# A change to a kernel

A Trainium2 kernel in Tile for eight cores. Each change is traced through the code before it is run; then its result is given, and at the end why.

## The inputs

From the reference program:

~~~python
D_MODEL = 1024
BATCH = 1
SEQ = 2048
DEPTH = 1
EXPAND = 2
D_MIX = EXPAND * D_MODEL
D_CONV = D_MIX // 2
D_LRU = D_MIX - D_CONV
N_CONV_HEADS = 8
N_LRU_HEADS = 16
LRU_HEAD_DIM = D_LRU // N_LRU_HEADS
SHORT_CONV_WIDTH = 3
LRU_CONV_WIDTH = 4
RG_LRU_C = 8.0
RMS_EPS = 1e-6
IN_COLS = 4 * D_CONV + 2 * D_LRU
kernel_name = "hymba_shortconv_rglru_hybrid"
_drawn_inputs = setup_float32
def setup_float32(seed: int = 0) -> dict:
    key = jax.random.key(0)
    ks = jax.random.split(key, 16)
    f32 = jnp.float32
    x = jax.random.normal(ks[0], (BATCH, SEQ, D_MODEL), f32)
    ln_g = 1.0 + 0.02 * jax.random.normal(ks[1], (D_MODEL,), f32)
    w_in = jax.random.normal(ks[2], (D_MODEL, IN_COLS), f32) * D_MODEL ** -0.5
    conv_w = jax.random.normal(ks[3], (SHORT_CONV_WIDTH, D_CONV), f32) * SHORT_CONV_WIDTH ** -0.5
    lru_conv_w = jax.random.normal(ks[4], (LRU_CONV_WIDTH, D_LRU), f32) * LRU_CONV_WIDTH ** -0.5
    lru_conv_b = 0.02 * jax.random.normal(ks[5], (D_LRU,), f32)
    w_a = jax.random.normal(ks[6], (N_LRU_HEADS, LRU_HEAD_DIM, LRU_HEAD_DIM), f32) * LRU_HEAD_DIM ** -0.5
    b_a = 0.02 * jax.random.normal(ks[7], (D_LRU,), f32)
    w_i = jax.random.normal(ks[8], (N_LRU_HEADS, LRU_HEAD_DIM, LRU_HEAD_DIM), f32) * LRU_HEAD_DIM ** -0.5
    b_i = 0.02 * jax.random.normal(ks[9], (D_LRU,), f32)
    a_init = jax.random.uniform(ks[10], (D_LRU,), f32, minval=0.9, maxval=0.999)
    lam = jnp.log(a_init) - jnp.log1p(-a_init)
    conv_out_g = 1.0 + 0.02 * jax.random.normal(ks[11], (D_CONV,), f32)
    lru_out_g = 1.0 + 0.02 * jax.random.normal(ks[12], (D_LRU,), f32)
    w_out = jax.random.normal(ks[13], (D_MIX, D_MODEL), f32) * D_MIX ** -0.5
    final_g = 1.0 + 0.02 * jax.random.normal(ks[14], (D_MODEL,), f32)
    return {"x": x, "ln_g": ln_g, "w_in": w_in, "conv_w": conv_w,
            "lru_conv_w": lru_conv_w, "lru_conv_b": lru_conv_b,
            "w_a": w_a, "b_a": b_a, "w_i": w_i, "b_i": b_i, "lam": lam,
            "conv_out_g": conv_out_g, "lru_out_g": lru_out_g,
            "w_out": w_out, "final_g": final_g}
def setup_float32(seed=0):
    import zlib
    import numpy as np
    out = dict(_drawn_inputs(seed))
    spreads = {}
    factors = {'ln_g': 2.87,
     'b_a': 8.0,
     'b_i': 8.0,
     'conv_out_g': 32.34,
     'lru_out_g': 32.691,
     'final_g': 8.26,
     'lru_conv_b': 3.058}
    for name, (base, spread) in spreads.items():
        noise = np.random.default_rng([zlib.crc32(name.encode()), seed]).standard_normal(out[name].shape)
        drawn = base * np.exp(spread * noise) if base else spread * noise
        out[name] = __import__('jax').numpy.asarray(drawn.astype(out[name].dtype))
    for name, factor in factors.items():
        out[name] = (out[name] * factor).astype(out[name].dtype)
    return out
def setup_inputs():
    return {k: jnp.asarray(v).astype(jnp.bfloat16) for k, v in setup_float32(0).items()}
~~~

## The kernel

This version passes the check below.

~~~python
from contextlib import ExitStack
import ml_dtypes
import numpy as np
import concourse.bass as bass
from concourse import mybir
from concourse.masks import make_identity
from concourse.libnrt import PhysicalAddress, get_dma_mask_from_physical, logical_to_physical_core_id
ACT = mybir.ActivationFunctionType
ALU = mybir.AluOpType
AX = mybir.AxisListType
BF = mybir.dt.bfloat16
F32 = mybir.dt.float32
NLE = "natural_log_exp_and_others"
SILU = "silu_and_others"
ALL8 = [list(range(8))]
def input_shard_spec():
    return {"x": (None, ("core_a", "core_b", "hbm"), None)}
def constants():
    ca = np.zeros((128, 384), np.float32)
    ca[:, :128] = np.eye(128)
    ca[:, 128:256] = 1.0 / 128
    for h in range(2):
        ca[h * 64:h * 64 + 64, 256 + h * 64:320 + h * 64] = 1.0 / 64
    ct = np.zeros((8, 32), np.float32)
    for r in range(8):
        for i in range(8):
            ct[r, i] = 1.0 if (0 < i < r) else 0.0
            ct[r, 8 + i] = 0.0 if (i < r or i == 0) else 1.0
            ct[r, 16 + i] = 1.0 if i < r else 0.0
            ct[r, 24 + i] = 1.0 if i == r - 1 else 0.0
    return ca.astype(ml_dtypes.bfloat16), ct
def kernel(tc, ins, outs):
    nc = tc.nc
    pe, dve, act, pl, sp = nc.tensor, nc.vector, nc.scalar, nc.gpsimd, nc.sync
    ca, ct = constants()
    ca_d = nc.inline_tensor(ca, name="const_a")
    ct_d = nc.inline_tensor(ct, name="const_t")
    x2 = ins["x"].rearrange("b s d -> (b s) d")
    out2 = outs[0].rearrange("b s d -> (b s) d")
    w_in, w_out = ins["w_in"], ins["w_out"]
    with ExitStack() as st:
        E = mybir.EngineType
        st.enter_context(tc.manual_schedule(engines={E.PE, E.Activation, E.Pool, E.SP}))
        P = st.enter_context(tc.sbuf_pool(name="P", bufs=1))
        R = st.enter_context(tc.sbuf_pool(name="R", bufs=2))
        PS = st.enter_context(tc.psum_pool(name="PS", bufs=6))
        PG = st.enter_context(tc.psum_pool(name="PG", bufs=2))
        def T(name, shape, dt=BF, tag=None):
            return P.tile(shape, dt, name=name, tag=tag or name)
        def psum(name, dt=F32, n=512):
            return PS.tile([128, n], dt, name=name, tag="ps")
        def psg(name):
            return PG.tile([128, 512], F32, name=name, tag="pg")
        xt = [T(f"x{i}", [128, 1024]) for i in range(2)]
        cat = T("cat", [128, 384])
        lgr = T("lgr", [8, 128])
        rows = T("rows", [104, 128])
        sp.dma_start(out=xt[0][:], in_=x2[0:128, :])
        act.dma_start(out=lgr[:], in_=ins["ln_g"].rearrange("(j p) -> j p", p=128))
        sp.dma_start(out=xt[1][:], in_=x2[128:256, :])
        make_identity(nc, cat[:, 0:128])
        off = {}
        r0 = 0
        for nm, n in (("lam", 8), ("lru_conv_w", 32), ("lru_conv_b", 8), ("b_a", 8), ("b_i", 8), ("conv_w", 24),
                      ("conv_out_g", 8), ("lru_out_g", 8)):
            src = ins[nm]
            src = src.rearrange("k (j p) -> (k j) p", p=128) if len(src.shape) == 2 else src.rearrange("(j p) -> j p", p=128)
            pl.dma_start(out=rows[r0:r0 + n, :], in_=src)
            off[nm] = r0
            r0 += n
        wgc = T("wgc", [128, 4, 8, 256], tag="big0")
        wxl = T("wxl", [128, 4, 8, 256], tag="big1")
        wgl = T("wgl", [128, 4, 8, 256])
        wc1 = T("wc1", [128, 2, 8, 512])
        wcv = [[T(f"wc{q}{i}", [128, 8, 512]) for i in range(2)] if q != 1 else [wc1[:, 0], wc1[:, 1]] for q in range(3)]
        loads = []
        def after(ins, other):
            tc.add_manual_dep(ins.ins, other.ins.name,
                              mybir.DependencyInfo(mybir.DependencyClass.Sync, mybir.DependencyReason.DATA))
        def big_load(out, in_, depth=3):
            ins = sp.dma_start(out=out, in_=in_)
            if len(loads) >= depth:
                after(ins, loads[-depth])
            loads.append(ins)
        def wload(t, col, n, depth=3):
            big_load(t, w_in[:, col:col + n].rearrange("(k p) c -> p k c", p=128), depth)
        for k in (0, 4):
            big_load(wgc[:, 0, k:k + 4], w_in[k * 128:k * 128 + 512, 3072:3328].rearrange("(k p) c -> p k c", p=128))
        for p in range(1, 4):
            wload(wgc[:, p], 3072 + 256 * p, 256)
        pid = sp.partition_id()
        tab = T("tab", [128, 32], F32)
        wload(wxl[:, 0], 4096, 256)
        sp.dma_start(out=tab[:], in_=ct_d[bass.ds(pid, 1), :].squeeze(0).partition_broadcast(128))
        wag = T("wag", [128, 8, 128])
        wig = T("wig", [128, 8, 128])
        zz = T("zz", [128, 512], tag="m1")
        dve.memset(zz[:], 0.0)
        dve.memset(wag[:].bitcast(mybir.dt.uint32), 0)
        dve.memset(wig[:].bitcast(mybir.dt.uint32), 0)
        wload(wxl[:, 1], 4096 + 256, 256, 2)
        for s in range(2):
            for w, t in (("w_a", wag), ("w_i", wig)):
                sp.dma_start(out=t[s * 64:(s + 1) * 64, :, s * 64:(s + 1) * 64],
                             in_=ins[w].rearrange("(j s) d e -> s d j e", s=2)[s])
        for p in range(2, 4):
            wload(wgl[:, p - 2], 5120 + 256 * (p - 2), 256)
            wload(wxl[:, p], 4096 + 256 * p, 256)
        wload(wgl[:, 2], 5120 + 256 * 2, 256)
        wload(wgl[:, 3], 5120 + 256 * 3, 256)
        for i in range(2):
            for q, col in ((1, 1024), (2, 2048), (0, 0)):
                for c in range(2):
                    wload(wcv[q][i][:, :, 256 * c:256 * c + 256], col + 512 * i + 256 * c, 256)
        woa = T("woa", [128, 2, 4, 1024], tag="big0")
        wo = [woa[:, 0], woa[:, 1]] + [T(f"wo{i}", [128, 4, 1024])[:] for i in (2, 3)]
        def wo_load(i):
            for c in range(2):
                r = i * 512 + c * 256
                big_load(wo[i][:, 2 * c:2 * c + 2, :], w_out[r:r + 256, :].rearrange("(k p) d -> p k d", p=128))
        sp.dma_start(out=cat[:, 128:384], in_=ca_d[:, 128:384])
        wo_load(0)
        wo_load(1)
        ident = cat[:, 0:128]
        act.preload_act_table_set(NLE)
        epst = T("epst", [128, 2], F32)
        dve.memset(epst[:, 0:1], 1e-6)
        dve.memset(epst[:, 1:2], 1e-18)
        warm = psg("warm")
        head = st.enter_context(ExitStack())
        head.enter_context(tc.manual_schedule(engines={E.DVE}))
        xT = T("xT", [128, 8, 260])
        xg = T("xg", [128, 8, 256], tag="sq")
        ss = T("ss", [128, 8], F32)
        scr = T("scr", [128, 1024])
        lng = T("lng", [128, 8], F32)
        ones = T("ones", [128, 128])
        dve.memset(ones[:], 1.0)
        dia = T("dia", [128, 2, 2, 128], tag="mu1")
        rbc = T("rbc", [128, 256], F32, tag="y_t")
        def ln_stats(i):
            act.activation(scr[:, 0:512], xt[i][:, 0:512], ACT.Square, scale=1.0 / 32, accum_out=ss[:, 4 * i:4 * i + 1])
            dve.scalar_tensor_tensor(scr[:, 512:1024], xt[i][:, 512:1024], 1.0 / 1024, xt[i][:, 512:1024],
                                     ALU.mult, ALU.mult, accum_out=ss[:, 4 * i + 1:4 * i + 2])
        def ln_eps(i):
            dve.tensor_scalar(ss[:, 4 * i + 1:4 * i + 2], ss[:, 4 * i + 1:4 * i + 2], 1e-6, None, ALU.add)
        def ln_rs(i):
            act.activation(ss[:, 4 * i + 2:4 * i + 3], ss[:, 4 * i:4 * i + 1], ACT.Ln, bias=ss[:, 4 * i + 1:4 * i + 2])
            act.activation(ss[:, 4 * i + 3:4 * i + 4], ss[:, 4 * i + 2:4 * i + 3], ACT.Exp, scale=-0.5)
        def ln_dia(i):
            rs = ss[:, 4 * i + 3:4 * i + 4]
            dve.tensor_scalar(dia[:, i, 0], ident, rs, None, ALU.mult)
            dve.scalar_tensor_tensor(dia[:, i, 1], ident, rs, dia[:, i, 0], ALU.mult, ALU.subtract)
        tps = {}
        def transpose(i):
            tps[i] = [PS.tile([128, 8, 128], BF, name="tp", tag="ps") for _ in range(2)]
            for k in range(8):
                pe.transpose(tps[i][k // 5][:, k, :], xt[i][:, k * 128:(k + 1) * 128], ident)
        def evac(i):
            lo = i * 128
            for k0, k1 in ((0, 3), (3, 5)):
                dve.tensor_tensor(xg[:, k0:k1, lo:lo + 128], tps[i][0][:, k0:k1],
                                  lng[:, k0:k1].unsqueeze(2).to_broadcast([128, k1 - k0, 128]), ALU.mult)
            for k in (5, 6, 7):
                act.activation(xg[:, k, lo:lo + 128], tps[i][1][:, k, :], ACT.Copy, scale=lng[:, k:k + 1])
        def warm_up(n):
            for _ in range(n):
                pe.matmul(warm[:], lhsT=zz[:, 0:128], rhs=zz[:], start=True, stop=True)
        warm_up(5)
        pl0 = psg("pl0")
        pl0b = pl0[:].bitcast(BF)
        pe.transpose(pl0b[:, 0:8], lgr[:], ident[0:8, 0:8])
        dve.tensor_copy(lng[:], pl0b[:, 0:8])
        ln_stats(0)
        transpose(0)
        ln_eps(0)
        evac(0)
        transpose(1)
        warm_up(2)
        evac(1)
        ln_rs(0)
        ln_stats(1)
        ln_eps(1)
        ln_rs(1)
        ln_dia(0)
        ln_dia(1)
        sgc = T("sgc", [128, 8, 256])
        gps = {}
        def g_silu(p, sg):
            act.activation(sg[:, 2 * p:2 * p + 2, :], gps[p][:].rearrange("p (t s) -> p t s", t=2), ACT.Silu)
        def g_mm(w, p, x, ks=range(8), ts=(0, 1)):
            for t in ts:
                for k in ks:
                    pe.matmul(gps[p, t], lhsT=w[:, p, k, t * 128:(t + 1) * 128], rhs=x[:, k], start=(k == 0),
                              stop=(k == 7))
        def g_psum(p):
            gps[p] = psum("gps")
            for t in range(2):
                gps[p, t] = gps[p][:, t * 256:(t + 1) * 256]
        g_psum(0)
        gps["b"] = psum("gpb")
        gps[0, 1] = gps["b"][:, 0:256]
        g_mm(wgc, 0, xg, range(4))
        g_mm(wgc, 0, xg, range(4, 8))
        g_psum(1)
        g_mm(wgc, 1, xg, ts=(0,))
        rbp = psg("rbp")
        for i in range(2):
            for h in range(2):
                pe.matmul(rbp[:, i * 128:(i + 1) * 128], lhsT=ones[:], rhs=dia[:, i, h], start=(h == 0), stop=(h == 1))
        dve.tensor_copy(rbc[:], rbp[:, 0:256])
        hx = T("hx", [128, 8, 4])
        dve.tensor_tensor(hx[:], xg[:, :, 252:256], rbc[:, 252:256].unsqueeze(1).to_broadcast([128, 8, 4]), ALU.mult)
        xn = xT[:, :, 4:260]
        def norm_x(eng, k):
            eng.tensor_tensor(xn[:, k:k + 2], xg[:, k:k + 2], rbc[:].unsqueeze(1).to_broadcast([128, 2, 256]), ALU.mult)
        evh = T("evh", [128, 8, 32])
        with tc.collective(replica_groups=ALL8, shared_outs=[evh[:]], sems=1) as cc:
            inc = cc.remote_dma_broadcast_einops(evh[:], hx[:].rearrange("p k f -> p (k f)"), remote_sem=cc.sems[0],
                                                 repeat="R p f -> S p R f")
            norm_x(pl, 6)
            cc.wait_inc(cc.sems[0], inc, acquire=[evh[:]])
        gpre = [T(f"gpre{p}", [128, 2, 256], F32, tag=f"xn{p}") for p in range(2)]
        pp = psg("pp")
        ppb = pp[:].bitcast(BF)
        pe.transpose(ppb[:, 0:104], rows[:], ident[0:104, 0:104])
        g_mm(wgc, 1, xg, ts=(1,))
        prm = T("prm", [128, 104], F32)
        def pcol(nm, idx):
            return prm[:, off[nm] + idx:off[nm] + idx + 1]
        lam = prm[:, off["lam"]:off["lam"] + 8]
        ls = T("ls", [128, 8, 8], F32)
        L = lambda i: ls[:, i, :]
        s4 = T("s4", [128, 8], F32)
        hba = T("hba", [128, 16], F32)
        norm_x(dve, 0)
        norm_x(dve, 2)
        act.copy(prm[:], ppb[:, 0:104])
        dve.tensor_scalar(L(7), lam, -1.0, None, ALU.mult)
        dve.tensor_tensor(L(0), lam, L(7), ALU.max)
        act.activation(L(1), L(0), ACT.Exp, scale=-1.0)
        norm_x(dve, 4)
        dve.tensor_scalar(L(2), L(1), 1.0, None, ALU.add)
        act.activation(L(3), L(2), ACT.Ln)
        act.preload_act_table_set(SILU)
        for t in range(2):
            dve.tensor_tensor(gpre[0][:, t], gps[0, t], rbc[:], ALU.mult)
        dve.tensor_tensor(gpre[1][:], gps[1][:].rearrange("p (t s) -> p t s", t=2),
                          rbc[:].unsqueeze(1).to_broadcast([128, 2, 256]), ALU.mult)
        dve.tensor_scalar(L(4), L(2), -1.0, None, ALU.add)
        dve.tensor_tensor(L(4), L(1), L(4), ALU.subtract)
        dve.reciprocal(L(5), L(2))
        dve.tensor_tensor(L(4), L(4), L(5), ALU.mult)
        dve.tensor_scalar(L(7), L(7), 0.0, None, ALU.max)
        dve.tensor_tensor(L(4), L(4), L(7), ALU.add)
        dve.tensor_tensor(L(3), L(3), L(4), ALU.add)
        dve.tensor_scalar(s4[:], L(3), -4.0, None, ALU.mult)
        dve.tensor_scalar(hba[:], prm[:, off["b_a"]:off["b_a"] + 16], 0.5, None, ALU.mult)
        for p in range(2):
            act.activation(sgc[:, 2 * p:2 * p + 2, :], gpre[p][:], ACT.Silu)
        for p in range(2, 4):
            g_psum(p)
            g_mm(wgc, p, xn)
            g_silu(p, sgc)
        for j in range(8):
            pl.tensor_scalar(sgc[:, j, :], sgc[:, j, :], pcol("conv_out_g", j), 0.0, ALU.mult, ALU.add)
        htmp = T("htmp", [128, 32, 8])
        dve.tensor_tensor(htmp[:], evh[:].rearrange("p r f -> p f r"),
                          tab[:, 24:32].unsqueeze(1).to_broadcast([128, 32, 8]), ALU.mult)
        with nc.allow_low_precision("one nonzero term"):
            dve.tensor_reduce(xT[:, :, 0:4], htmp[:].rearrange("p (k f) r -> p k f r", f=4), AX.X, ALU.add)
        head.close()
        la = T("la", [128, 8, 256], F32)
        t2 = T("t2", [128, 8, 256], F32)
        iu = T("iu", [128, 8, 256])
        rsum = T("rsum", [128, 8], F32)
        pxs, ubs = {}, {}
        def pe_x(j):
            pxs[j] = psum("px")
            for k in range(8):
                pe.matmul(pxs[j][:, 0:260], lhsT=wxl[:, j // 2, k, (j % 2) * 128:(j % 2 + 1) * 128], rhs=xT[:, k, :],
                          start=(k == 0), stop=(k == 7))
        def u_taps(j):
            px = pxs[j]
            u32 = R.tile([128, 256], F32, name="u32", bufs=3)
            act.activation(u32[:], px[:, 1:257], ACT.Identity, scale=pcol("lru_conv_w", j), bias=pcol("lru_conv_b", j))
            for k in (1, 2):
                dve.scalar_tensor_tensor(u32[:], px[:, 1 + k:257 + k], pcol("lru_conv_w", k * 8 + j), u32[:], ALU.mult, ALU.add)
            ubs[j] = R.tile([128, 256], BF, name="ub", bufs=3)
            dve.scalar_tensor_tensor(ubs[j][:], px[:, 4:260], pcol("lru_conv_w", 24 + j), u32[:], ALU.mult, ALU.add)
        def gates(j):
            pg = psg("pg")
            pe.matmul(pg[:, 0:256], lhsT=wag[:, j, :], rhs=ubs[j][:], start=True, stop=True)
            pe.matmul(pg[:, 256:512], lhsT=wig[:, j, :], rhs=ubs[j][:], start=True, stop=True)
            rt = R.tile([128, 256], F32, name="rt")
            act.activation(rt[:], pg[:, 0:256], ACT.Tanh, scale=0.5, bias=hba[:, j:j + 1], accum_out=rsum[:, j:j + 1])
            it = R.tile([128, 256], BF, name="it")
            act.activation(it[:], pg[:, 256:512], ACT.Tanh, scale=0.5, bias=hba[:, 8 + j:9 + j])
            pl.tensor_scalar(la[:, j, :], rt[:], s4[:, j:j + 1], s4[:, j:j + 1], ALU.mult, ALU.add)
            if j % 2 == 0:
                i1 = R.tile([128, 256], F32, name="i1", bufs=1)
                pl.tensor_scalar(i1[:], it[:], 1.0, 1.0, ALU.mult, ALU.add)
                pl.tensor_tensor(iu[:, j, :], i1[:], ubs[j][:], ALU.mult)
            else:
                dve.scalar_tensor_tensor(iu[:, j, :], it[:], 1.0, ubs[j][:], ALU.add, ALU.mult)
        cs = T("cs", [128, 8, 260])
        y_t = T("y_t", [128, 8, 256])
        sqc = T("sqc", [128, 8, 256], tag="sq")
        cvs, cxs, cxp = {}, {}, {}
        def proj(q, h, out, lo, n):
            for k in range(8):
                pe.matmul(out, lhsT=wcv[q][h // 4][:, k, (h % 4) * 128:(h % 4 + 1) * 128], rhs=xT[:, k, lo:lo + n],
                          start=(k == 0), stop=(k == 7))
        pcs = {}
        def pe_c(h):
            pcs[h] = psum("pc")
            proj(1, h, pcs[h][:, 0:260], 0, 260)
        def conv_c(h):
            pe_c(h)
            act.copy(cs[:, h, :], pcs[h][:, 0:260])
        def conv_x(h):
            px = psum("pxc")
            proj(2, h, px[:, 0:260], 0, 260)
            cxs[h] = R.tile([128, 260], BF, name="cx", bufs=5)
            cxp[h] = px
        def conv_cx(h):
            px = cxp[h]
            dve.tensor_tensor(cxs[h][:], cs[:, h, :], px[:, 0:260], ALU.mult)
        def taps(h, on_pool, part=2):
            if h % 2 == 0 and part != 1:
                cvs[h // 2] = R.tile([128, 2, 256], F32, name="cv", bufs=3)
            cv = cvs[h // 2][:, h % 2, :]
            cx = cxs[h]
            w = [pcol("conv_w", 8 * k + h) for k in range(3)]
            if on_pool:
                tmp = R.tile([128, 256], F32, name="ctmp", bufs=1)
                pl.tensor_scalar(cv, cx[:, 2:258], w[0], 0.0, ALU.mult, ALU.add)
                for k in (1, 2):
                    pl.tensor_scalar(tmp[:], cx[:, 2 + k:258 + k], w[k], 0.0, ALU.mult, ALU.add)
                    pl.tensor_tensor(cv, cv, tmp[:], ALU.add)
            else:
                if part != 1:
                    act.activation(cv, cx[:, 2:258], ACT.Copy, scale=w[0])
                for k in (1, 2) if part else ():
                    dve.scalar_tensor_tensor(cv, cx[:, 2 + k:258 + k], w[k], cv, ALU.mult, ALU.add)
        def conv_b(i):
            pb = psum("pb")
            for t in range(2):
                proj(0, 2 * i + t, pb[:, t * 256:(t + 1) * 256], 4, 256)
            return pb
        def conv_y(i, pb):
            s = slice(2 * i, 2 * i + 2)
            dve.tensor_tensor(y_t[:, s, :], cvs[i][:], pb[:].rearrange("p (t s) -> p t s", t=2), ALU.mult)
        def conv_sq(i):
            s = slice(2 * i, 2 * i + 2)
            act.activation(sqc[:, s, :], y_t[:, s, :], ACT.Square)
        sgl = T("sgl", [128, 8, 256])
        def g_unit(n):
            p, t = divmod(n, 2)
            if t == 0:
                g_psum(p)
            g_mm(wgl, p, xn, ts=(t,))
            if t == 1:
                g_silu(p, sgl)
                for j in (2 * p, 2 * p + 1):
                    pl.tensor_scalar(sgl[:, j, :], sgl[:, j, :], pcol("lru_out_g", j), 0.0, ALU.mult, ALU.add)
        pe_x(0)
        pe_x(1)
        u_taps(0)
        units = {1: (0,), 2: (1,), 3: (2,), 4: (3,), 5: (4,), 6: (5, 6), 7: (7,)}
        for j in range(8):
            if j < 6:
                pe_x(j + 2)
            if j < 7:
                u_taps(j + 1)
            for n in units.get(j, ()):
                g_unit(n)
            if j == 7:
                pe_c(0)
            gates(j)
            if j == 4:
                act.activation(t2[:, 0:4, :], la[:, 0:4, :], ACT.Tanh, scale=-1.0)
            if j == 6:
                act.activation(t2[:, 4:6, :], la[:, 4:6, :], ACT.Tanh, scale=-1.0)
        st.enter_context(tc.manual_schedule(engines={E.DVE}))
        act.activation(t2[:, 6:8, :], la[:, 6:8, :], ACT.Tanh, scale=-1.0)
        carry = T("carry", [128, 16], F32)
        at = T("at", [128, 8], F32)
        m1 = {}
        mu = {}
        G = [slice(0, 4), slice(4, 8)]
        act.preload_act_table_set(NLE)
        def decay_a(g):
            act.activation(la[:, G[g], :], la[:, G[g], :], ACT.Exp)
        def decay_l(g):
            m1[g] = T("m1", [128, 4, 256], F32, tag=("m1", "sq")[g])
            act.activation(m1[g][:], t2[:, G[g], :], ACT.Ln, scale=0.5, bias=epst[:, 1:2])
            act.activation(t2[:, G[g], :], t2[:, G[g], :], ACT.Ln, bias=1.0)
        def decay_s(g):
            dve.tensor_tensor(m1[g][:], m1[g][:], t2[:, G[g], :], ALU.subtract)
        def decay_m(g):
            mu[g] = T("mu", [128, 4, 256], tag=("scr", "mu1")[g])
            act.activation(mu[g][:], m1[g][:], ACT.Exp, scale=0.5)
        def drive(g):
            dve.tensor_tensor(iu[:, G[g], :], mu[g][:], iu[:, G[g], :], ALU.mult)
        def scan1(j):
            dve.tensor_tensor_scan(t2[:, j, :], la[:, j, :], iu[:, j, :], 0.0, ALU.mult, ALU.add)
        def X(*hs):
            for h in hs:
                conv_x(h)
        def C(*hs):
            for h in hs:
                conv_c(h)
        def norm(i, sq, mat, z):
            sl = slice(2 * i, 2 * i + 2)
            ps = psg("pn")
            pe.matmul(ps[:], lhsT=mat, rhs=sq[:, sl, :].rearrange("p t s -> p (t s)"), start=True, stop=True)
            l1 = R.tile([128, 512], F32, name="l1", bufs=2)
            act.activation(l1[:], ps[:], ACT.Ln, bias=epst[:, 0:1])
            r1 = R.tile([128, 512], BF, name="r1", bufs=4)
            act.activation(r1[:], l1[:], ACT.Exp, scale=-0.5)
            return lambda: dve.tensor_tensor(z[:, sl, :], z[:, sl, :], r1[:].rearrange("p (t s) -> p t s", t=2), ALU.mult)
        def lru_norm(i):
            return norm(i, sql, cat[:, 256:384], sgl)
        def conv_norm(i):
            return norm(i, sqc, cat[:, 128:256], sgc)
        def gate_y(eng, i):
            sl = slice(2 * i, 2 * i + 2)
            eng.tensor_tensor(sgc[:, sl, :], sgc[:, sl, :], y_t[:, sl, :], ALU.mult)
        def CX(h):
            if h:
                pe_c(h)
            conv_x(h)
        def cs_copy(eng, h):
            (eng.tensor_copy if eng is dve else eng.copy)(cs[:, h, :], pcs[h][:, 0:260])
        decay_l(0)
        dve.scalar_tensor_tensor(at[:], rsum[:], 256.0, s4[:], ALU.add, ALU.mult)
        CX(0)
        cs_copy(dve, 0)
        conv_cx(0)
        taps(0, True)
        CX(1)
        cs_copy(dve, 1)
        conv_cx(1)
        taps(1, True)
        decay_l(1)
        decay_s(0)
        CX(2)
        cs_copy(dve, 2)
        conv_cx(2)
        taps(2, True)
        decay_s(1)
        decay_m(0)
        decay_a(0)
        drive(0)
        decay_m(1)
        CX(3)
        cs_copy(dve, 3)
        conv_cx(3)
        taps(3, True)
        scan1(0)
        scan1(1)
        decay_a(1)
        act.activation(carry[:, 0:8], at[:], ACT.Exp)
        scan1(2)
        scan1(3)
        drive(1)
        CX(4)
        cs_copy(act, 4)
        conv_cx(4)
        scan1(4)
        scan1(5)
        pb0 = conv_b(0)
        CX(5)
        cs_copy(act, 5)
        pb1 = conv_b(1)
        scan1(6)
        scan1(7)
        carry_done = dve.tensor_copy(carry[:, 8:16], t2[:, :, 255:256].rearrange("p j o -> p (j o)"))
        conv_y(0, pb0)
        conv_sq(0)
        conv_cx(5)
        conv_y(1, pb1)
        conv_sq(1)
        every = T("every", [128, 8, 16], F32)
        with tc.collective(replica_groups=ALL8, shared_outs=[every[:]], sems=1) as cc:
            taps(4, True)
            inc = cc.remote_dma_broadcast_einops(every[:], carry[:], remote_sem=cc.sems[0], repeat="R p f -> S p R f")
            gate_y(pl, 0)
            cc.wait_inc(cc.sems[0], inc, acquire=[every[:]])
        taps(5, True)
        gate_y(pl, 1)
        del loads[:]
        loads += [carry_done] * 3
        wo_load(2)
        wo_load(3)
        fg = T("fg", [128, 1024], tag="wgl")
        sp.dma_start(out=fg[:], in_=ins["final_g"][:].partition_broadcast(128))
        CX(6)
        cs_copy(act, 6)
        z0 = conv_norm(0)
        conv_cx(6)
        CX(7)
        cs_copy(act, 7)
        taps(6, False, 0)
        z1 = conv_norm(1)
        cA = T("cA", [128, 8, 8], F32)
        cH = T("cH", [128, 8, 8], F32)
        cS = T("cS", [128, 8, 8], F32)
        ev = every[:].rearrange("p r (w j) -> p w j r", w=2)
        def tb(c):
            return tab[:, c:c + 8].unsqueeze(1).to_broadcast([128, 8, 8])
        def fl(t):
            return t[:].rearrange("p j r -> p (j r)")
        def combine():
            dve.tensor_tensor(cA[:], ev[:, 0], tb(0), ALU.mult)
            dve.tensor_tensor(cA[:], cA[:], tb(8), ALU.add)
            dve.tensor_tensor(cH[:], ev[:, 1], tb(16), ALU.mult)
            dve.tensor_tensor_scan(fl(cS), fl(cA), fl(cH), 0.0, ALU.mult, ALU.add)
        hb = T("hb", [128, 8, 256], tag="t2")
        zc, zl = sgc, sgl
        sql = T("sql", [128, 8, 256], tag="m1")
        def scan2(j):
            dve.tensor_tensor_scan(hb[:, j, :], la[:, j, :], iu[:, j, :], cS[:, j, 7:8], ALU.mult, ALU.add)
        def sq_h(i):
            sl = slice(2 * i, 2 * i + 2)
            act.activation(sql[:, sl, :], hb[:, sl, :], ACT.Square)
        def gate_h(eng, i):
            sl = slice(2 * i, 2 * i + 2)
            eng.tensor_tensor(sgl[:, sl, :], sgl[:, sl, :], hb[:, sl, :], ALU.mult)
        combine()
        pb2 = conv_b(2)
        scan2(0)
        scan2(1)
        gate_h(pl, 0)
        conv_cx(7)
        taps(7, False, 0)
        sq_h(0)
        taps(6, False, 1)
        z0()
        taps(7, False, 1)
        l0 = lru_norm(0)
        conv_y(2, pb2)
        conv_sq(2)
        gate_y(pl, 2)
        pb3 = conv_b(3)
        z2 = conv_norm(2)
        z1()
        scan2(2)
        scan2(3)
        gate_h(pl, 1)
        conv_y(3, pb3)
        conv_sq(3)
        sq_h(1)
        gate_y(pl, 3)
        scan2(4)
        z2()
        scan2(5)
        scr = T("scr2", [128, 1024], tag="scr")
        ot = [T(f"ot{i}", [128, 1024], tag=f"xn{i}") for i in range(2)]
        fs = T("fs", [128, 8], F32)
        po = {}
        def po_first(i, d):
            po[i, d] = psum("po")
            if i == 1:
                pe.matmul(po[i, d][:], lhsT=ident, rhs=xt[i][:, d * 512:(d + 1) * 512], start=True, stop=False)
        def po_mm(i, d, z, half, ks):
            for k in ks:
                pe.matmul(po[i, d][:], lhsT=z[:, k, i * 128:(i + 1) * 128],
                          rhs=wo[half * 2 + k // 4][:, k % 4, d * 512:(d + 1) * 512],
                          start=(i == 0 and half == 0 and k == 0), stop=(half == 1 and k == 7))
        hres = T("hres", [128, 2, 512], F32, tag="sq")
        def fin_sq(i, d):
            sl = slice(d * 512, (d + 1) * 512)
            h = po[i, d][:]
            if i == 0:
                dve.tensor_tensor(hres[:, d, :], po[i, d][:], xt[i][:, sl], ALU.add)
                h = hres[:, d, :]
            act.activation(scr[:, sl], h, ACT.Square, scale=1.0 / 32, accum_out=fs[:, 4 * i + d:4 * i + d + 1])
            return h
        def fin_out(i, hs):
            b = 4 * i
            act.activation(fs[:, b + 2:b + 3], fs[:, b + 1:b + 2], ACT.Ln, bias=fs[:, b:b + 1])
            act.activation(fs[:, b + 3:b + 4], fs[:, b + 2:b + 3], ACT.Exp, scale=-0.5)
            act.activation(scr[:, 0:512], hs[0], ACT.Copy, scale=fs[:, b + 3:b + 4])
            dve.scalar_tensor_tensor(ot[i][:, 512:1024], hs[1], fs[:, b + 3:b + 4], fg[:, 512:1024], ALU.mult, ALU.mult)
            dve.tensor_tensor(ot[i][:, 0:512], scr[:, 0:512], fg[:, 0:512], ALU.mult)
        def fin_eps(i):
            dve.tensor_scalar(fs[:, 4 * i:4 * i + 1], fs[:, 4 * i:4 * i + 1], 1e-6, None, ALU.add)
        def last(i):
            hs = []
            for d in range(2):
                po_mm(i, d, zl, 1, range(8))
                hs.append(fin_sq(i, d))
                if d == 0:
                    fin_eps(i)
            fin_out(i, hs)
        for d in range(2):
            po_first(0, d)
            po_mm(0, d, zc, 0, range(4))
        z3 = conv_norm(3)
        gate_h(pl, 2)
        scan2(6)
        scan2(7)
        po_first(1, 0)
        po_mm(1, 0, zc, 0, range(4))
        l1 = lru_norm(1)
        sq_h(2)
        z3()
        dve.tensor_tensor(sql[:, 6:8, :], hb[:, 6:8, :], hb[:, 6:8, :], ALU.mult)
        gate_h(dve, 3)
        l0()
        l1()
        for d in range(2):
            po_mm(0, d, zc, 0, (4, 5))
        lru_norm(2)()
        po_mm(1, 0, zc, 0, (4, 5))
        for d in range(2):
            po_mm(0, d, zc, 0, (6, 7))
        lru_norm(3)()
        for ks in (range(6), (6, 7)):
            for d in range(2):
                po_mm(0, d, zl, 1, ks)
                if ks[0]:
                    hs = [] if d == 0 else hs
                    hs.append(fin_sq(0, d))
        fin_eps(0)
        fin_out(0, hs)
        po_mm(1, 0, zc, 0, (6, 7))
        po_first(1, 1)
        po_mm(1, 1, zc, 0, range(8))
        last(1)
        fin = [T(f"fin{i}", [128, 8, 1024], tag=("big1", "wc1")[i]) for i in range(2)]
        groups = [(i, (r,)) for i in range(2) for r in (1, 2, 4, 5, 6, 3, 7)]
        def sem_of(i, r):
            return [n for n, (gi, rs) in enumerate(groups) if gi == i and r in rs][0]
        with tc.collective(replica_groups=ALL8, shared_outs=[fin[0][:], fin[1][:]], sems=len(groups)) as cc:
            for arm in tc.SwitchCoreId([mybir.EngineType.Pool], n=128):
                rank = arm.logical % 8
                root = logical_to_physical_core_id(arm.logical - rank, arm.node_id_4, trn_type="TRN2")
                mask = get_dma_mask_from_physical(arm.pa.phys, root)
                dst = PhysicalAddress.from_phys(root, node_id=arm.node_id_4)
                for i in range(2):
                    if rank != 0:
                        cc.remote_dma(fin[i][:, rank, :], ot[i][:], remote_sem=cc.sems[sem_of(i, rank)], pid=dst.pnc,
                                      routing_id=dst.rid, dma_engine_mask=mask)
                if rank == 0:
                    cc.wait_entry_barrier(synchronizes=[fin[0][:], fin[1][:]])
                    for i, rs in groups:
                        cc.wait_inc(cc.sems[sem_of(i, rs[0])], sum(16 if r < 4 else 8 for r in rs),
                                    acquire=[fin[i][:, r, :] for r in rs])
        o4 = out2.rearrange("(r i p) d -> i p r d", r=8, i=2)
        with tc.If(pid == 0):
            for i in range(2):
                for r in (0, 1, 2, 4, 5, 6, 3, 7):
                    sp.dma_start(out=o4[i][:, r], in_=fin[i][:, r, :] if r else ot[i][:])
~~~

## The check

Each version is built for the chip and then run in the instruction-level simulator with its race detector on. The run must end, and the outputs must be finite and agree with the reference within bounds. A version can fail by a data race, a semaphore race, a deadlock, NaN or inf, wrong values, a read of memory that it has not written, or a refusal by the build. The simulator fills memory that was never written with NaN and refuses most reads of bytes that still belong to an earlier tile. Tile gives a tile its slot at its first write; tiles of one tag take their slots in the order in which the code first writes them, while other ready work may be reordered; a deadlock over slots is found when the kernel is built.

## Change 1, to the kernel above

~~~diff
--- before.py
+++ after.py
@@ -221,10 +221,12 @@
             norm_x(pl, 6)
             cc.wait_inc(cc.sems[0], inc, acquire=[evh[:]])
         gpre = [T(f"gpre{p}", [128, 2, 256], F32, tag=f"xn{p}") for p in range(2)]
+        g_mm(wgc, 1, xg, ts=(1,))
         pp = psg("pp")
         ppb = pp[:].bitcast(BF)
         pe.transpose(ppb[:, 0:104], rows[:], ident[0:104, 0:104])
-        g_mm(wgc, 1, xg, ts=(1,))
+        g_psum(2)
+        g_mm(wgc, 2, xg)
         prm = T("prm", [128, 104], F32)
         def pcol(nm, idx):
             return prm[:, off[nm] + idx:off[nm] + idx + 1]
@@ -233,6 +235,15 @@
         L = lambda i: ls[:, i, :]
         s4 = T("s4", [128, 8], F32)
         hba = T("hba", [128, 16], F32)
+        gpre.append(T("gpre2", [128, 2, 256], F32, tag="mu1"))
+        def pre(p):
+            if p == 0:
+                for t in range(2):
+                    dve.tensor_tensor(gpre[0][:, t], gps[0, t], rbc[:], ALU.mult)
+            else:
+                dve.tensor_tensor(gpre[p][:], gps[p][:].rearrange("p (t s) -> p t s", t=2),
+                                  rbc[:].unsqueeze(1).to_broadcast([128, 2, 256]), ALU.mult)
+            act.activation(sgc[:, 2 * p:2 * p + 2, :], gpre[p][:], ACT.Silu)
         norm_x(dve, 0)
         norm_x(dve, 2)
         act.copy(prm[:], ppb[:, 0:104])
@@ -240,13 +251,20 @@
         dve.tensor_tensor(L(0), lam, L(7), ALU.max)
         act.activation(L(1), L(0), ACT.Exp, scale=-1.0)
         norm_x(dve, 4)
+        g_psum(3)
+        g_mm(wgc, 3, xn)
         dve.tensor_scalar(L(2), L(1), 1.0, None, ALU.add)
         act.activation(L(3), L(2), ACT.Ln)
         act.preload_act_table_set(SILU)
-        for t in range(2):
-            dve.tensor_tensor(gpre[0][:, t], gps[0, t], rbc[:], ALU.mult)
-        dve.tensor_tensor(gpre[1][:], gps[1][:].rearrange("p (t s) -> p t s", t=2),
-                          rbc[:].unsqueeze(1).to_broadcast([128, 2, 256]), ALU.mult)
+        pre(0)
+        pre(1)
+        htmp = T("htmp", [128, 32, 8])
+        dve.tensor_tensor(htmp[:], evh[:].rearrange("p r f -> p f r"),
+                          tab[:, 24:32].unsqueeze(1).to_broadcast([128, 32, 8]), ALU.mult)
+        with nc.allow_low_precision("one nonzero term"):
+            dve.tensor_reduce(xT[:, :, 0:4], htmp[:].rearrange("p (k f) r -> p k f r", f=4), AX.X, ALU.add)
+        pre(2)
+        g_silu(3, sgc)
         dve.tensor_scalar(L(4), L(2), -1.0, None, ALU.add)
         dve.tensor_tensor(L(4), L(1), L(4), ALU.subtract)
         dve.reciprocal(L(5), L(2))
@@ -256,19 +274,8 @@
         dve.tensor_tensor(L(3), L(3), L(4), ALU.add)
         dve.tensor_scalar(s4[:], L(3), -4.0, None, ALU.mult)
         dve.tensor_scalar(hba[:], prm[:, off["b_a"]:off["b_a"] + 16], 0.5, None, ALU.mult)
-        for p in range(2):
-            act.activation(sgc[:, 2 * p:2 * p + 2, :], gpre[p][:], ACT.Silu)
-        for p in range(2, 4):
-            g_psum(p)
-            g_mm(wgc, p, xn)
-            g_silu(p, sgc)
         for j in range(8):
             pl.tensor_scalar(sgc[:, j, :], sgc[:, j, :], pcol("conv_out_g", j), 0.0, ALU.mult, ALU.add)
-        htmp = T("htmp", [128, 32, 8])
-        dve.tensor_tensor(htmp[:], evh[:].rearrange("p r f -> p f r"),
-                          tab[:, 24:32].unsqueeze(1).to_broadcast([128, 32, 8]), ALU.mult)
-        with nc.allow_low_precision("one nonzero term"):
-            dve.tensor_reduce(xT[:, :, 0:4], htmp[:].rearrange("p (k f) r -> p k f r", f=4), AX.X, ALU.add)
         head.close()
         la = T("la", [128, 8, 256], F32)
         t2 = T("t2", [128, 8, 256], F32)
@@ -367,7 +374,7 @@
         pe_x(0)
         pe_x(1)
         u_taps(0)
-        units = {1: (0,), 2: (1,), 3: (2,), 4: (3,), 5: (4,), 6: (5, 6), 7: (7,)}
+        units = {j: (j,) for j in range(8)}
         for j in range(8):
             if j < 6:
                 pe_x(j + 2)
@@ -375,8 +382,10 @@
                 u_taps(j + 1)
             for n in units.get(j, ()):
                 g_unit(n)
+            if j == 6:
+                pe_c(0)
             if j == 7:
-                pe_c(0)
+                conv_x(0)
             gates(j)
             if j == 4:
                 act.activation(t2[:, 0:4, :], la[:, 0:4, :], ACT.Tanh, scale=-1.0)
@@ -430,7 +439,7 @@
         def CX(h):
             if h:
                 pe_c(h)
-            conv_x(h)
+                conv_x(h)
         def cs_copy(eng, h):
             (eng.tensor_copy if eng is dve else eng.copy)(cs[:, h, :], pcs[h][:, 0:260])
         decay_l(0)
@@ -539,97 +548,109 @@
         taps(6, False, 1)
         z0()
         taps(7, False, 1)
+        conv_y(2, pb2)
+        gate_y(pl, 2)
+        pb3 = psum("pb")
+        proj(0, 6, pb3[:, 0:256], 4, 256)
         l0 = lru_norm(0)
-        conv_y(2, pb2)
         conv_sq(2)
-        gate_y(pl, 2)
-        pb3 = conv_b(3)
-        z2 = conv_norm(2)
+        proj(0, 7, pb3[:, 256:512], 4, 256)
         z1()
         scan2(2)
         scan2(3)
         gate_h(pl, 1)
+        sq_h(1)
         conv_y(3, pb3)
-        conv_sq(3)
-        sq_h(1)
         gate_y(pl, 3)
         scan2(4)
-        z2()
-        scan2(5)
         scr = T("scr2", [128, 1024], tag="scr")
         ot = [T(f"ot{i}", [128, 1024], tag=f"xn{i}") for i in range(2)]
-        fs = T("fs", [128, 8], F32)
+        fs = T("fs", [128, 16], F32)
+        parts = {0: (0, 512), 1: (512, 512), 2: (512, 256), 3: (768, 256)}
         po = {}
         def po_first(i, d):
             po[i, d] = psum("po")
             if i == 1:
-                pe.matmul(po[i, d][:], lhsT=ident, rhs=xt[i][:, d * 512:(d + 1) * 512], start=True, stop=False)
+                lo, n = parts[d]
+                pe.matmul(po[i, d][:, 0:n], lhsT=ident, rhs=xt[i][:, lo:lo + n], start=True, stop=False)
         def po_mm(i, d, z, half, ks):
+            lo, n = parts[d]
             for k in ks:
-                pe.matmul(po[i, d][:], lhsT=z[:, k, i * 128:(i + 1) * 128],
-                          rhs=wo[half * 2 + k // 4][:, k % 4, d * 512:(d + 1) * 512],
+                pe.matmul(po[i, d][:, 0:n], lhsT=z[:, k, i * 128:(i + 1) * 128],
+                          rhs=wo[half * 2 + k // 4][:, k % 4, lo:lo + n],
                           start=(i == 0 and half == 0 and k == 0), stop=(half == 1 and k == 7))
         hres = T("hres", [128, 2, 512], F32, tag="sq")
         def fin_sq(i, d):
-            sl = slice(d * 512, (d + 1) * 512)
-            h = po[i, d][:]
+            lo, n = parts[d]
+            h = po[i, d][:, 0:n]
             if i == 0:
-                dve.tensor_tensor(hres[:, d, :], po[i, d][:], xt[i][:, sl], ALU.add)
+                dve.tensor_tensor(hres[:, d, :], h, xt[i][:, lo:lo + n], ALU.add)
                 h = hres[:, d, :]
-            act.activation(scr[:, sl], h, ACT.Square, scale=1.0 / 32, accum_out=fs[:, 4 * i + d:4 * i + d + 1])
+            c = 8 * i + d
+            act.activation(scr[:, lo:lo + n], h, ACT.Square, scale=1.0 / 32, accum_out=fs[:, c:c + 1])
             return h
-        def fin_out(i, hs):
-            b = 4 * i
-            act.activation(fs[:, b + 2:b + 3], fs[:, b + 1:b + 2], ACT.Ln, bias=fs[:, b:b + 1])
-            act.activation(fs[:, b + 3:b + 4], fs[:, b + 2:b + 3], ACT.Exp, scale=-0.5)
-            act.activation(scr[:, 0:512], hs[0], ACT.Copy, scale=fs[:, b + 3:b + 4])
-            dve.scalar_tensor_tensor(ot[i][:, 512:1024], hs[1], fs[:, b + 3:b + 4], fg[:, 512:1024], ALU.mult, ALU.mult)
-            dve.tensor_tensor(ot[i][:, 0:512], scr[:, 0:512], fg[:, 0:512], ALU.mult)
-        def fin_eps(i):
-            dve.tensor_scalar(fs[:, 4 * i:4 * i + 1], fs[:, 4 * i:4 * i + 1], 1e-6, None, ALU.add)
-        def last(i):
-            hs = []
-            for d in range(2):
-                po_mm(i, d, zl, 1, range(8))
-                hs.append(fin_sq(i, d))
-                if d == 0:
-                    fin_eps(i)
-            fin_out(i, hs)
+        def fin_pre(i, d, h, out):
+            lo, n = parts[d]
+            dve.tensor_tensor(out, h, fg[:, lo:lo + n], ALU.mult)
+        def fin_rs(i, d):
+            b = 8 * i
+            act.activation(fs[:, b + 4:b + 5], fs[:, b + d:b + d + 1], ACT.Ln, bias=fs[:, b:b + 1])
+            act.activation(fs[:, b + 5:b + 6], fs[:, b + 4:b + 5], ACT.Exp, scale=-0.5)
+            return fs[:, b + 5:b + 6]
         for d in range(2):
             po_first(0, d)
             po_mm(0, d, zc, 0, range(4))
+            if d == 0:
+                z2 = conv_norm(2)
+                conv_sq(3)
+        z2()
+        scan2(5)
+        gate_h(pl, 2)
+        po_first(1, 0)
+        po_mm(1, 0, zc, 0, range(4))
         z3 = conv_norm(3)
-        gate_h(pl, 2)
+        sq_h(2)
         scan2(6)
         scan2(7)
-        po_first(1, 0)
-        po_mm(1, 0, zc, 0, range(4))
-        l1 = lru_norm(1)
-        sq_h(2)
         z3()
         dve.tensor_tensor(sql[:, 6:8, :], hb[:, 6:8, :], hb[:, 6:8, :], ALU.mult)
         gate_h(dve, 3)
         l0()
-        l1()
         for d in range(2):
             po_mm(0, d, zc, 0, (4, 5))
-        lru_norm(2)()
+        lru_norm(1)()
         po_mm(1, 0, zc, 0, (4, 5))
         for d in range(2):
             po_mm(0, d, zc, 0, (6, 7))
+        lru_norm(2)()
+        po_mm(1, 0, zc, 0, (6, 7))
         lru_norm(3)()
-        for ks in (range(6), (6, 7)):
-            for d in range(2):
-                po_mm(0, d, zl, 1, ks)
-                if ks[0]:
-                    hs = [] if d == 0 else hs
-                    hs.append(fin_sq(0, d))
-        fin_eps(0)
-        fin_out(0, hs)
-        po_mm(1, 0, zc, 0, (6, 7))
-        po_first(1, 1)
-        po_mm(1, 1, zc, 0, range(8))
-        last(1)
+        pf = T("pf", [128, 1024], F32, tag="t2")
+        po_mm(0, 0, zl, 1, range(8))
+        h0 = fin_sq(0, 0)
+        dve.tensor_scalar(fs[:, 0:1], fs[:, 0:1], 1e-6, None, ALU.add)
+        fin_pre(0, 0, h0, h0)
+        po_mm(0, 1, zl, 1, range(8))
+        h1 = fin_sq(0, 1)
+        rs = fin_rs(0, 1)
+        act.activation(ot[0][:, 0:512], h0, ACT.Copy, scale=rs)
+        dve.scalar_tensor_tensor(ot[0][:, 512:1024], h1, rs, fg[:, 512:1024], ALU.mult, ALU.mult)
+        for d in (2, 3):
+            po_first(1, d)
+            po_mm(1, d, zc, 0, range(8))
+        po_mm(1, 0, zl, 1, range(8))
+        h0 = fin_sq(1, 0)
+        fin_pre(1, 0, h0, pf[:, 0:512])
+        po_mm(1, 2, zl, 1, range(8))
+        h2 = fin_sq(1, 2)
+        fin_pre(1, 2, h2, pf[:, 512:768])
+        dve.tensor_scalar(fs[:, 8:9], fs[:, 8:9], 1e-6, fs[:, 10:11], ALU.add, ALU.add)
+        po_mm(1, 3, zl, 1, range(8))
+        h3 = fin_sq(1, 3)
+        rs = fin_rs(1, 3)
+        act.activation(ot[1][:, 0:512], pf[:, 0:512], ACT.Copy, scale=rs)
+        dve.scalar_tensor_tensor(ot[1][:, 768:1024], h3, rs, fg[:, 768:1024], ALU.mult, ALU.mult)
+        dve.tensor_scalar(ot[1][:, 512:768], pf[:, 512:768], rs, None, ALU.mult)
         fin = [T(f"fin{i}", [128, 8, 1024], tag=("big1", "wc1")[i]) for i in range(2)]
         groups = [(i, (r,)) for i in range(2) for r in (1, 2, 4, 5, 6, 3, 7)]
         def sem_of(i, r):
~~~

### Trace

1. Hunks in order.
 - `g_mm(wgc, 1, xg, ts=(1,))` moves before the `pp` transpose; `g_psum(2)` and `g_mm(wgc, 2, xg)` are added (tag "ps").
 - `gpre2` is added with tag "mu1"; `pre(p)` is added.
 - `g_psum(3); g_mm(wgc, 3, xn)` moves up. The halo reduce (`evh`, `tab`, `htmp`, `xT[:, :, 0:4]`) moves before the `L(4)` chain. Old gpre/Silu/`g_psum` lines go.
 - `units` becomes one unit per j; `pe_c(0)` runs at j=6, `conv_x(0)` at j=7; `CX(0)` becomes empty.
 - The tail is reordered: `pb3` is projected in two halves, `fs` is [128,16], `parts` splits output 1 into 512/256/256, and `pf` (tag "t2") replaces `fin_out`/`last`.

2. Are the pass-2 gates right with unnormalized input? `g_mm(wgc, 2, xg)` reads `xg`, written by both `evac` calls. `pre(2)` multiplies `gps[2]` by `rbc`, then Silu writes `sgc[:, 4:6]`. Pass 3 uses `xn`, whose four pairs are written by `norm_x(pl, 6)` and `norm_x(dve, 0/2/4)`, all traced before `g_mm(wgc, 3, xn)`, and goes straight to `g_silu(3, sgc)`. All eight `sgc` rows are written before the Pool `conv_out_g` loop. `gps[0,1]` still names `gpb` when `pre(0)` reads it, because `g_psum(2)` and `g_psum(3)` set only keys for 2 and 3.

3. Tag "mu1": first writes run `dia` (1024 B), `gpre2` (2·256·4 = 2048 B), `mu[1]` (4·256·2 = 2048 B). The last `dia` reader is the `rbp` matmul, traced before `pre(2)`; the last `gpre2` reader is its Silu, before `decay_m(1)`. The slot neither grows nor forms a cycle.

4. PSUM in the head: four `tp` tiles, freed by the evacs, then gps0, gpb, gps1, gps2, gps3. Five are live at once against `bufs=6`. PE needs nothing later than itself: gps2 and gps3 take slots that `evac(0)`/`evac(1)` release. Within gps2, t=0 finishes its eight matmuls before t=1 issues its start. The Trainium skill (PSUM) says a start clears bits for the whole bank but not data, so the finished half survives.

5. Can the earlier halo reduce hang DVE? It waits on `evh` and `tab`. The broadcast source `hx` is written earlier on DVE; Pool issues the broadcast after the earlier code. The `tab` DMA precedes `wo_load(0)` on SP, which is the load that waits for `wgc` (tag "big0") to be released. The last `wgc` reader, `g_mm(wgc, 3, xn)`, needs only earlier work. No edge returns. The write touches columns 0:4; the pass-3 matmuls read 4:260, and `pe_x(0)` follows the write in trace order.

6. Main loop slots. j=0: px0, px1, px2, gps0; px0 is consumed by `u_taps(0)`. j=3: px5 arrives when px0..px3 have had their readers traced, unit 3 closes gps1. j=6: gps3 and pc0. j=7: unit 7 closes gps3, pxc0 is added. Never more than four tiles need be live. All units 0..7 run once, with `g_silu` on odd n. `pe_c(0)` and `conv_x(0)` run once each; `if h:` now covers both lines of `CX`, so `pcs[0]`, `cxp[0]` and `cxs[0]` exist before `cs_copy(dve, 0)` and `conv_cx(0)`.

7. Tail, convolution side. `conv_y(2, pb2)` follows pool taps 4 and 5; `conv_y(3, pb3)` follows both parts of taps 6 and 7. `pb3` is filled by h=6 into 0:256 and h=7 into 256:512, with only another bank's `lru_norm(0)` matmul between. `conv_sq(2)` precedes `conv_norm(2)`, and `conv_sq(3)` precedes `conv_norm(3)`.
 `r1` has four slots: z0, z1, l0, z2, then z3 reuses z0's, norm 1 reuses z1's, norm 2 reuses z2's (`z2()` already traced), norm 3 reuses z3's. Does any wait point forward? None does.

8. LRU side: `scan2(4)`, then `scan2(5)`, then `gate_h(pl, 2)` and `sq_h(2)`; `scan2(6/7)` precede the DVE square and `gate_h(dve, 3)`. Each `sgl` pair gets one gate and one norm factor before `po_mm(..., zl, ...)`.

9. Accumulation counts. po(0,d): zc 0-3 after z0/z1, 4-5 after `z2()`, 6-7 after `z3()`, then zl 0-7. po(1,0): identity start, zc 0-3, 4-5, 6-7, zl 0-7. po(1,2) and po(1,3): identity start on `xt[1][:, 512:768]` and `[:, 768:1024]`, zc 0-7, zl 0-7. Each has its own bank; five po tiles fit in six once `pb2` and `pb3` are read.

10. Statistics and scaling. i=0: `fs` columns 0 and 1, epsilon into 0, results in 4 and 5. i=1: columns 8, 10, 11; `fs[8]+1e-6+fs[10]` is the bias and column 11 the input, so all 1024 columns count; results go to 12 and 13. The mixed operand (immediate, then fp32 [P,1] pointer) fits the VectorE scalar rules, with column 10 written by `fin_sq(1, 2)`.
 `fin_pre(0, 0, h0, h0)` multiplies `hres` in place after ACT's square has read it, a tracked write-after-read. ot[0] is h·fg·rs in both halves. ot[1] covers 0:512, 512:768, 768:1024, each once. DVE reads at most one PSUM input in each. ACT and DVE reads of one po bank would collide if simultaneous; Tile serializes same-bank pairs of two engines.

11. `pf` in "t2": first write is `fin_pre(1, 0)`, and the last `hb` readers (`gate_h(dve, 3)`, the square) come earlier; 4096 B fits in 8192. `hres` ("sq") starts after `conv_norm(3)` read `sqc`. `scr2` ("scr") follows `drive(0)`, the last reader of `mu[0]`.

12. Space: P sums to 185,440 B with `fs` at 64, R to 26,784 B (cx padded to 544), total 212,224 against about 212,800. The 32 B growth leaves about 600 B.

13. Weighing: no fault was found. The riskiest new access is `gpre2` in "mu1" together with the earlier `evh` read; the `rbp` matmul's place before `pre(2)` and `cc.wait_inc(..., acquire=[evh[:]])` close them. The remaining doubt is a builder check on a rarely used form. The forecast is a pass.

Verdict before the run: it passes the check (chance of passing: 90 in 100).

### Result

The version passed the check.

## Why change 1 passed

A near version read memory that it had not written, or went out of bounds:

~~~text
concourse.bass_interp.WorkerFailure: Worker process crashed during simulation: 1 (exit code 1), 2 (exit code 1), 3 (exit code 1), 4 (exit code 1), 5 (exit code 1), 6 (exit code 1), 7 (exit code 1), 8 (exit code 1)
Worker 1 raised RuntimeError: Attempt to read data for sbuf tensor xT_190 (id: 27) accessed memory that's uninitialized
(The other workers' errors are in this exception's `raised`, and on stderr.)
~~~

From that version to this one:

~~~diff
--- before.py
+++ after.py
@@ -228,6 +228,4 @@
         g_psum(2)
         g_mm(wgc, 2, xg)
-        g_psum(3)
-        g_mm(wgc, 3, xn)
         prm = T("prm", [128, 104], F32)
         def pcol(nm, idx):
@@ -254,4 +252,6 @@
         act.activation(L(1), L(0), ACT.Exp, scale=-1.0)
         norm_x(dve, 4)
+        g_psum(3)
+        g_mm(wgc, 3, xn)
         dve.tensor_scalar(L(2), L(1), 1.0, None, ALU.add)
         act.activation(L(3), L(2), ACT.Ln)
@@ -604,7 +604,7 @@
                 z2 = conv_norm(2)
                 conv_sq(3)
-                gate_h(pl, 2)
         z2()
         scan2(5)
+        gate_h(pl, 2)
         po_first(1, 0)
         po_mm(1, 0, zc, 0, range(4))
~~~

The easiest place to break was the early third gate pass. `g_mm(wgc, 3, xn)` reads `xn`, which is `xT[:, :, 4:260]`, for k = 0 to 7. The four pairs are written by `norm_x(pl, 6)` and `norm_x(dve, 0)`, `norm_x(dve, 2)`, `norm_x(dve, 4)`. Here the call follows `norm_x(dve, 4)`, so all four writes are traced first and each matmul waits for the write of the row that it reads.

The near version called `g_mm(wgc, 3, xn)` right after `g_mm(wgc, 2, xg)`. Only rows 6 and 7 had a traced writer then, so rows 0 to 5 were read with no dependency on any write. The message, "sbuf tensor xT_190 ... uninitialized", fits this; it names no instruction, but the moved `g_mm(wgc, 3, xn)` is the only access to `xT` that differs between the two versions. The rule is from the code and the dependency tracking: a read traced before its write does not wait for it. Pass 2 could go early because it reads `xg` and is scaled by `rbc` in `pre(2)`.

The third hunk corrects a second ordering: `gate_h(pl, 2)` reads `hb` rows 4 and 5, and the near version called it before `scan2(5)` wrote row 5. The near run stopped at `xT`, so that effect was not run.

On a chip. No chip run of this version is shown, and a pass in the simulator leaves that open.

The trace in hindsight. The forecast was right. Step 2 decided it: it lists the four `norm_x` pairs and finds all "traced before `g_mm(wgc, 3, xn)`". Step 8 puts `scan2(5)` before `gate_h(pl, 2)`, the other place the near version differed. The space count recounts to 185,440 + 26,784 = 212,224 B, about 600 B below about 212,800. Step 13 named `gpre2` and `evh` as riskiest, whereas the near version shows the `xn` read was the place that broke; step 2 had closed it. The pass settles the doubt over a builder check on a rarely used form.

To carry over. When a matmul pass is moved earlier, list the writers of every row it reads and check that each is traced before the call; a pass reading raw `xg` may move further than one reading `xn`. Do the same for an elementwise op that covers two scanned rows.
